# A change to a kernel

A Trainium2 kernel in Tile for eight cores. Each change is traced through the code before it is run; then its result is given, and at the end why.

## The inputs

From the reference program:

~~~python
D_MODEL = 2048
BATCH = 1
SEQ = 512
DEPTH = 1
CHUNK = 64
N_META = 16
SSM_WIDTH = D_MODEL // 2
SSM_GROUP = 16
SSM_GROUPS = SSM_WIDTH // SSM_GROUP
SSM_STATE = 64
SB_WIDTH = D_MODEL // 2
SB_HEADS = 8
SB_HEAD_DIM = SB_WIDTH // SB_HEADS
Q_BLOCK = 128
IN_WIDTH = 2 * SSM_WIDTH + 4 * SB_WIDTH
DEEPNORM_ALPHA = (2.0 * DEPTH) ** 0.25
DEEPNORM_BETA = (8.0 * DEPTH) ** -0.25
LN_EPS = 1e-5
DT_MIN = 1e-3
DT_MAX = 1e-1
kernel_name = "hybrid_s5_stickbreaking_gated_deepnorm"
~~~

The reference program's inputs, by name, type and shape, before any split over the cores:

~~~text
x: bfloat16 [1, 512, 2048]
meta_tokens: bfloat16 [16, 2048]
w_in: bfloat16 [1, 2048, 6144]
ssm_lambda_re: bfloat16 [1, 64, 64]
ssm_lambda_im: bfloat16 [1, 64, 64]
ssm_log_dt: bfloat16 [1, 64]
ssm_b_re: bfloat16 [1, 64, 64, 16]
ssm_b_im: bfloat16 [1, 64, 64, 16]
ssm_c_re: bfloat16 [1, 64, 16, 64]
ssm_c_im: bfloat16 [1, 64, 16, 64]
ssm_d: bfloat16 [1, 64, 16]
w_glu: bfloat16 [1, 1024, 2048]
b_glu: bfloat16 [1, 2048]
w_branch_ssm: bfloat16 [1, 1024, 2048]
w_branch_sb: bfloat16 [1, 1024, 2048]
w_gate: bfloat16 [1, 2048, 4096]
b_gate: bfloat16 [1, 4096]
w_out: bfloat16 [1, 2048, 2048]
ln_gain: bfloat16 [1, 2048]
ln_bias: bfloat16 [1, 2048]
~~~

## The kernel

This version passes the check below.

~~~python
import math
import concourse.bass as bass
from concourse import mybir
BF = mybir.dt.bfloat16
F32 = mybir.dt.float32
AF = mybir.ActivationFunctionType
OP = mybir.AluOpType
ALL = ("core_a", "core_b", "hbm")
ALPHA = 2.0 ** 0.25
EPS = 1e-5
TWO_PI = 2.0 * math.pi
C1 = 6.28125
C2 = TWO_PI - C1
MAGIC = 12582912.0
PI_SAFE = 3.1415925
NCH = 65
def input_shard_spec():
    return {
        "x": (None, None, ALL),
        "meta_tokens": (None, ALL),
        "ssm_lambda_re": (None, ALL, None),
        "ssm_lambda_im": (None, ALL, None),
        "ssm_log_dt": (None, ALL),
        "ssm_b_re": (None, ALL, None, None),
        "ssm_b_im": (None, ALL, None, None),
        "ssm_c_re": (None, ALL, None, None),
        "ssm_c_im": (None, ALL, None, None),
        "ssm_d": (None, ALL, None),
        "w_branch_ssm": (None, None, ALL),
        "w_branch_sb": (None, None, ALL),
        "w_out": (None, None, ALL),
        "ln_gain": (None, ALL),
        "ln_bias": (None, ALL),
    }
def kernel(tc, ins, outs):
    nc = tc.nc
    x = ins["x"]
    out = outs[0]
    w_in = ins["w_in"]
    V, S, G, PE, SP = nc.vector, nc.scalar, nc.gpsimd, nc.tensor, nc.sync
    groups = [list(range(8))]
    with (
        tc.sbuf_pool(name="wt", bufs=1) as wt,
        tc.sbuf_pool(name="ac", bufs=1) as ac,
        tc.sbuf_pool(name="tm", bufs=2) as tm,
        tc.psum_pool(name="mm", bufs=3) as mm,
        tc.psum_pool(name="aux", bufs=3) as aux,
        tc.psum_pool(name="px", bufs=1) as px,
    ):
        z_all = ac.tile([128, 8, 512], BF, name="z_all")
        s_all = ac.tile([128, 8, 512], BF, name="s_all")
        o_all = ac.tile([128, 8, 512], BF, name="o_all")
        xT = ac.tile([128, 8, 2, 528], BF, name="xT")
        xpiece = [(c, a, b) for c in range(2) for a, b in ((16, 272), (272, 528))]
        shared = [z_all, s_all, o_all]
        cc_guard = tc.collective(replica_groups=groups, shared_outs=[t[:] for t in [*shared, xT]], sems=len(shared) + 5)
        cc = cc_guard.__enter__()
        if True:
            sem_of = {id(t): s for t, s in zip(shared, cc.sems)}
            def allgather(dst, src):
                s = sem_of[id(dst)]
                inc = cc.remote_dma_broadcast_einops(dst[:], src, remote_sem=s, repeat="R p f -> S p R f")
                cc.wait_inc(s, inc, acquire=[dst[:]])
            xc = ac.tile([128, 4, 256], BF, name="xc")
            xv = x[0].rearrange("(t p) d -> p t d", p=128)
            S.dma_start(out=xc[:, 0:2, :], in_=xv[:, 0:2, :])
            SP.dma_start(out=xc[:, 2:4, :], in_=xv[:, 2:4, :])
            pid = nc.partition_id()
            ms = tc.manual_schedule(engines={mybir.EngineType.DVE, mybir.EngineType.Pool, mybir.EngineType.PE, mybir.EngineType.Activation, mybir.EngineType.SP})
            ms.__enter__()
            pp_guard = tc.sbuf_pool(name="pp", bufs=1)
            pp = pp_guard.__enter__()
            zero = ac.tile([128, 528], BF, name="zero")
            V.memset(zero[:], 0.0)
            ident = ac.tile([128, 128], BF, name="ident")
            G.memset(ident[:], 0.0)
            G.affine_select(
                out=ident[:], in_=ident[:], compare_op=OP.not_equal, fill=1.0, base=0, pattern=[[-1, 128]],
                channel_multiplier=1,
            )
            swp = ac.tile([128, 128], BF, name="swp")
            V.tensor_copy(swp[:, 0:64], ident[:, 64:128])
            V.tensor_copy(swp[:, 64:128], ident[:, 0:64])
            sgn = ac.tile([128, 1], F32, name="sgn")
            V.memset(sgn[0:64], 1.0)
            V.memset(sgn[64:128], -1.0)
            blk = ac.tile([128, 8, 16], BF, name="blk")
            G.memset(blk[:], 1.0)
            G.affine_select(
                out=blk[:], in_=blk[:], compare_op=OP.is_ge, fill=0.0, base=0, pattern=[[-16, 8], [0, 16]],
                channel_multiplier=1,
            )
            G.affine_select(
                out=blk[:], in_=blk[:], compare_op=OP.is_ge, fill=0.0, base=15, pattern=[[16, 8], [0, 16]],
                channel_multiplier=-1,
            )
            emask = [ac.tile([128, 1], F32, name=f"emask{e}") for e in range(2)]
            for e in range(2):
                V.tensor_reduce(
                    out=emask[e][:], in_=blk[:].rearrange("p (q e) c -> p q e c", e=2)[:, :, e, 0:1],
                    axis=mybir.AxisListType.XY, op=OP.max,
                )
            nio = ac.tile([128, NCH], F32, name="nio")
            G.iota(nio[:], pattern=[[1, NCH]], base=0, channel_multiplier=0, allow_small_or_imprecise_dtypes=True)
            mt_sb = ac.tile([16, 256], BF, name="mt_sb")
            w6 = [(pp if i in (0, 2, 3) else wt).tile([128, 16, 128], BF, name=f"w6_{i}") for i in range(6)]
            def load_w6(i, c):
                SP.dma_start(
                    out=w6[i][:].rearrange("p (r c) n -> p r c n", c=2)[:, :, c, :],
                    in_=w_in[0, :, bass.ds(pid * 128 + i * 1024, 128)].rearrange(
                        "(r c p) n -> p r c n", p=128, c=2
                    )[:, :, c, :],
                )
            nat = pp.tile([16, 128], BF, name="nat")
            natb = pp.tile([7, 128], BF, name="natb")
            ldt = ac.tile([128, 8], BF, name="ldt")
            bs1 = pp.tile([128, 8, 16], BF, name="bs1")
            cn1 = pp.tile([128, 128], BF, name="cn1")
            cn2 = pp.tile([128, 128], BF, name="cn2")
            br = ins["ssm_b_re"][0].rearrange("g p c -> p g c")
            bi = ins["ssm_b_im"][0].rearrange("g p c -> p g c")
            cr = ins["ssm_c_re"][0].rearrange("g c p -> (g c) p")
            ci = ins["ssm_c_im"][0].rearrange("g c p -> (g c) p")
            wg = wt.tile([128, 16, 2, 256], BF, name="wg")
            def load_wg(i, c):
                SP.dma_start(
                    out=wg[:].rearrange("p (r c) i n -> p r c i n", c=2)[:, :, c, i, :],
                    in_=ins["w_gate"][0, :, bass.ds(pid * 256 + i * 2048, 256)].rearrange(
                        "(r c p) n -> p r c n", p=128, c=2
                    )[:, :, c, :],
                )
            S.dma_start(out=nat[0:8, 0:64], in_=ins["ssm_lambda_re"][0])
            S.dma_start(out=nat[8:16, 0:64], in_=ins["ssm_lambda_im"][0])
            S.dma_start(out=ldt[:], in_=ins["ssm_log_dt"][0].partition_broadcast(128))
            S.dma_start(out=mt_sb[:], in_=ins["meta_tokens"][:, :])
            load_w6(0, 0)
            SP.dma_start(out=bs1[0:64], in_=br)
            SP.dma_start(out=bs1[64:128], in_=bi)
            SP.dma_start(out=cn1[:, 0:64], in_=cr)
            SP.dma_start(out=cn1[:, 64:128], in_=ci)
            load_wg(0, 0)
            load_w6(0, 1)
            SP.dma_start(
                out=natb[0:2, :],
                in_=ins["b_glu"].rearrange("o (i c) -> (o i) c", i=2)[:, bass.ds(pid * 128, 128)],
            )
            for i in range(2):
                SP.dma_start(
                    out=natb[2 + 2 * i : 4 + 2 * i, :],
                    in_=ins["b_gate"][0, bass.ds(pid * 256 + i * 2048, 256)].rearrange("(h p) -> h p", p=128),
                )
            SP.dma_start(out=natb[6:7, :], in_=ins["ssm_d"].rearrange("o g c -> o (g c)"))
            load_wg(0, 1)
            for i in (2, 3, 4, 5, 1):
                load_w6(i, 0)
                load_w6(i, 1)
            wl = wt.tile([128, 8, 2, 128], BF, name="wl")
            for i in range(2):
                SP.dma_start(
                    out=wl[:, :, i, :],
                    in_=ins["w_glu"][0, :, bass.ds(pid * 128 + i * 1024, 128)].rearrange("(k p) c -> p k c", p=128),
                )
            load_wg(1, 0)
            load_wg(1, 1)
            wbb = wt.tile([128, 8, 256], BF, name="wbb")
            SP.dma_start(out=wbb[:], in_=ins["w_branch_sb"][0].rearrange("(k p) c -> p k c", p=128))
            wbs = wt.tile([128, 8, 256], BF, name="wbs")
            SP.dma_start(out=wbs[:], in_=ins["w_branch_ssm"][0].rearrange("(k p) c -> p k c", p=128))
            wo = wt.tile([128, 16, 256], BF, name="wo")
            SP.dma_start(out=wo[:], in_=ins["w_out"][0].rearrange("(k p) c -> p k c", p=128))
            gain = ac.tile([128, 256], BF, name="gain")
            SP.dma_start(out=gain[:], in_=ins["ln_gain"][0].partition_broadcast(128))
            beta = ac.tile([128, 256], BF, name="beta")
            SP.dma_start(out=beta[:], in_=ins["ln_bias"][0].partition_broadcast(128))
            mine = ac.tile([128, 2, 528], BF, name="mine")
            warm = aux.tile([128, 512], F32, name="aux", tag="aux")
            def warm_up(n):
                for _ in range(n):
                    PE.matmul(warm[:], lhsT=zero[:, 0:128], rhs=zero[:, 0:512], start=True, stop=True)
            pu = mm.tile([128, 512], F32, name="mm", tag="mm")
            pm = px.tile([128, 3, 16], F32, name="pm")
            WT = [ac.tile([128, 8, 128], BF, name=f"WT{e}") for e in range(2)]
            CP = ac.tile([128, 8, 8, 32], BF, name="CP")
            MT = ac.tile([128, 8, 128], BF, name="MT")
            COS = ac.tile([128, 8, NCH], F32, name="COS")
            SSIN = ac.tile([128, 8, NCH], F32, name="SSIN")
            RD = ac.tile([128, 8, NCH], F32, name="RD")
            W = pp.tile([128, 8, 128], BF, name="W")
            X1b = pp.tile([128, 128], BF, name="X1b")
            CW = pp.tile([128, 8, 128], BF, name="CW")
            par = ac.tile([128, 16], F32, name="par")
            bia = ac.tile([128, 7], F32, name="bia")
            hbias = ac.tile([128, 5], F32, name="hbias")
            def small(name, n=8):
                return ac.tile([128, n], F32, name=name)
            ra = pp.tile([128, 8, NCH], F32, name="ra")
            ka = pp.tile([128, 8, NCH], F32, name="ka")
            hpi = ac.tile([128, 1], F32, name="hpi")
            V.memset(hpi[:], math.pi / 2)
            def prep():
                pt = aux.tile([128, 24], BF, name="aux", tag="aux")
                PE.transpose(pt[:, 0:16], nat[:], ident[0:16, 0:16])
                V.tensor_copy(par[:], pt[:, 0:16])
                LR, LI = par[:, 0:8], par[:, 8:16]
                DT = small("DT")
                S.activation(DT[:], ldt[:], AF.Exp)
                yield
                xl = small("xl")
                th = small("th")
                V.tensor_tensor(th[:], LI, DT[:], OP.mult)
                V.tensor_tensor(xl[:], LR, DT[:], OP.mult)
                mag = small("mag")
                S.activation(mag[:], xl[:], AF.Exp)
                r8 = small("r8")
                S.activation(r8[:], xl[:], AF.Exp, scale=8.0)
                kt = small("kt")
                rth = small("rth")
                den = small("den")
                t8 = small("t8")
                V.tensor_scalar(kt[:], th[:], 1.0 / TWO_PI, MAGIC, OP.mult, OP.add)
                V.tensor_tensor(den[:], LR, LR, OP.mult)
                V.tensor_scalar(kt[:], kt[:], -MAGIC, None, OP.add)
                V.tensor_tensor(t8[:], LI, LI, OP.mult)
                V.scalar_tensor_tensor(rth[:], kt[:], -C1, th[:], OP.mult, OP.add)
                V.tensor_tensor(den[:], den[:], t8[:], OP.add)
                V.scalar_tensor_tensor(rth[:], kt[:], -C2, rth[:], OP.mult, OP.add)
                V.reciprocal(den[:], den[:])
                V.tensor_scalar(rth[:], rth[:], PI_SAFE, -PI_SAFE, OP.min, OP.max)
                V.scalar_tensor_tensor(kt[:], rth[:], -1.0, rth[:], OP.mult, OP.max)
                yield
                sn = small("sn")
                cs = small("cs")
                S.activation(cs[:], kt[:], AF.Sin, scale=-1.0, bias=hpi[:])
                S.activation(sn[:], rth[:], AF.Sin)
                pbs = aux.tile([128, 8, 16], F32, name="aux", tag="aux")
                PE.matmul(pbs[:], lhsT=swp[:], rhs=bs1[:], start=True, stop=True)
                p8 = small("p8")
                k8 = small("k8")
                PR = ac.tile([128, 9, 8], F32, name="PR")
                PI = ac.tile([128, 9, 8], F32, name="PI")
                V.tensor_scalar(k8[:], rth[:], 8.0 / TWO_PI, MAGIC, OP.mult, OP.add)
                V.memset(PR[:, 0, :], 1.0)
                V.memset(PI[:, 0, :], 0.0)
                V.tensor_scalar(k8[:], k8[:], -MAGIC, None, OP.add)
                bs2 = pp.tile([128, 8, 16], F32, name="bs2")
                V.tensor_scalar(bs2[:], pbs[:], sgn[:], -1.0, OP.mult, OP.mult)
                V.scalar_tensor_tensor(p8[:], rth[:], 8.0 / TWO_PI, k8[:], OP.mult, OP.subtract)
                G.tensor_tensor(
                    ra[:], p8[:].unsqueeze(2).to_broadcast([128, 8, NCH]),
                    nio[:].unsqueeze(1).to_broadcast([128, 8, NCH]), OP.mult,
                )
                G.tensor_scalar(ka[:], ra[:], MAGIC, None, OP.add)
                G.tensor_scalar(ka[:], ka[:], -MAGIC, None, OP.add)
                G.tensor_tensor(ra[:], ra[:], ka[:], OP.subtract)
                S.activation(SSIN[0:64], ra[0:64], AF.Sin, scale=2.0 * PI_SAFE)
                S.activation(SSIN[64:128], ra[64:128], AF.Sin, scale=-2.0 * PI_SAFE)
                S.activation(ka[:], ra[:], AF.Abs)
                S.activation(COS[:], ka[:], AF.Sin, scale=-TWO_PI, bias=hpi[:])
                V.tensor_copy(cn2[:, 0:64], cn1[:, 64:128])
                V.tensor_copy(cn2[:, 64:128], cn1[:, 0:64])
                yield
                V.tensor_tensor(PR[:, 1, :], mag[:], cs[:], OP.mult)
                V.tensor_tensor(PI[:, 1, :], mag[:], sn[:], OP.mult)
                nr = small("nr")
                fr = small("fr")
                fi = small("fi")
                w4 = ac.tile([128, 4, 8], F32, name="w4")
                ft = [
                    lambda: V.tensor_scalar(nr[:], PR[:, 1, :], -1.0, None, OP.add),
                    lambda: V.tensor_tensor(w4[:, 0, :], PI[:, 1, :], LI, OP.mult),
                    lambda: V.tensor_tensor(w4[:, 1, :], PI[:, 1, :], LR, OP.mult),
                    lambda: V.tensor_tensor(w4[:, 2, :], nr[:], LR, OP.mult),
                    lambda: V.tensor_tensor(w4[:, 3, :], nr[:], LI, OP.mult),
                    lambda: V.tensor_tensor(fr[:], w4[:, 2, :], w4[:, 0, :], OP.add),
                    lambda: V.tensor_tensor(fi[:], w4[:, 1, :], w4[:, 3, :], OP.subtract),
                    lambda: V.tensor_tensor(fr[:], fr[:], den[:], OP.mult),
                    lambda: V.tensor_tensor(fi[:], fi[:], den[:], OP.mult),
                ]
                tq = [ac.tile([128, 4, 8], F32, name=f"tq{i}") for i in range(4)]
                for m in (1, 2, 4):
                    br_ = PR[:, m : m + 1, :].to_broadcast([128, m, 8])
                    bi_ = PI[:, m : m + 1, :].to_broadcast([128, m, 8])
                    ar_, ai_ = PR[:, 1 : m + 1, :], PI[:, 1 : m + 1, :]
                    for t_, a_, b_ in ((0, ar_, br_), (1, ai_, bi_), (2, ar_, bi_), (3, ai_, br_)):
                        V.tensor_tensor(tq[t_][:, 0:m, :], a_, b_, OP.mult)
                    for f_ in ft[:2]:
                        f_()
                    V.tensor_tensor(PR[:, m + 1 : 2 * m + 1, :], tq[0][:, 0:m, :], tq[1][:, 0:m, :], OP.subtract)
                    V.tensor_tensor(PI[:, m + 1 : 2 * m + 1, :], tq[2][:, 0:m, :], tq[3][:, 0:m, :], OP.add)
                    for f_ in ft[2:3]:
                        f_()
                    ft = ft[3:]
                X1 = ac.tile([128, 8, 16], F32, name="X1")
                X2 = pp.tile([128, 8, 16], F32, name="X2")
                xt = [pp.tile([128, 8, 16], F32, name=f"xt{i}") for i in range(2)]
                fr_b = fr[:].unsqueeze(2).to_broadcast([128, 8, 16])
                fi_b = fi[:].unsqueeze(2).to_broadcast([128, 8, 16])
                V.tensor_tensor(X1[:], bs1[:], fr_b, OP.mult)
                V.tensor_tensor(xt[0][:], bs2[:], fi_b, OP.mult)
                V.tensor_tensor(X2[:], bs2[:], fr_b, OP.mult)
                V.tensor_tensor(xt[1][:], bs1[:], fi_b, OP.mult)
                V.tensor_tensor(X1[:], X1[:], xt[0][:], OP.add)
                V.tensor_tensor(X2[:], X2[:], xt[1][:], OP.subtract)
                wa = pp.tile([128, 8, 8, 16], F32, name="wa")
                wb = pp.tile([128, 8, 8, 16], F32, name="wb")
                sh4 = [128, 8, 8, 16]
                V.tensor_tensor(
                    wa[:], PR[:, 7::-1, :].unsqueeze(3).to_broadcast(sh4), X1[:].unsqueeze(1).to_broadcast(sh4), OP.mult
                )
                V.tensor_tensor(
                    wb[:], PI[:, 7::-1, :].unsqueeze(3).to_broadcast(sh4), X2[:].unsqueeze(1).to_broadcast(sh4), OP.mult
                )
                V.tensor_tensor(
                    W[:].rearrange("p j (g c) -> p j g c", c=16), wa[:], wb[:], OP.add
                )
                V.tensor_copy(X1b[:], X1[:].rearrange("p g c -> p (g c)"))
                yield
                pc = aux.tile([128, 2, 128], BF, name="aux", tag="aux")
                PE.transpose(pc[:, 0, :], cn1[:], ident[:])
                PE.transpose(pc[:, 1, :], cn2[:], ident[:])
                Y1 = pp.tile([128, 8, 16], F32, name="Y1")
                Y2 = pp.tile([128, 8, 16], F32, name="Y2")
                V.tensor_scalar(Y1[:].rearrange("p g c -> p (g c)"), pc[:, 0, :], sgn[:], None, OP.mult)
                V.tensor_scalar(Y2[:].rearrange("p g c -> p (g c)"), pc[:, 1, :], -1.0, None, OP.mult)
                ca = pp.tile([128, 8, 9, 16], F32, name="ca")
                cb = pp.tile([128, 8, 9, 16], F32, name="cb")
                sh9 = [128, 8, 9, 16]
                G.tensor_tensor(
                    ca[:], PR[:].rearrange("p k g -> p g k").unsqueeze(3).to_broadcast(sh9),
                    Y1[:].unsqueeze(2).to_broadcast(sh9), OP.mult,
                )
                G.tensor_tensor(
                    cb[:], PI[:].rearrange("p k g -> p g k").unsqueeze(3).to_broadcast(sh9),
                    Y2[:].unsqueeze(2).to_broadcast(sh9), OP.mult,
                )
                yield
                V.tensor_copy(RD[:], r8[:].unsqueeze(2).to_broadcast([128, 8, NCH]))
                V.memset(RD[:, :, 0:1], 0.0)
                V.tensor_tensor(
                    CW[:].rearrange("p g (k c) -> p g k c", c=16), ca[:, :, 0:8, :], cb[:, :, 0:8, :], OP.add
                )
                yield
                for e in range(2):
                    G.tensor_tensor(
                        CP[:].rearrange("p (q e) j m -> p q e j m", e=2)[:, :, e, :, 16 * e : 16 * e + 16],
                        ca[:].rearrange("p (q e) k c -> p q e k c", e=2)[:, :, e, 1:9, :],
                        cb[:].rearrange("p (q e) k c -> p q e k c", e=2)[:, :, e, 1:9, :],
                        OP.add,
                    )
            def own_transposed(i):
                c, a, b = xpiece[i]
                pxt = aux.tile([128, 256], BF, name="aux", tag="aux")
                for t in range(2):
                    PE.transpose(
                        pxt[:, t * 128 : 128 + t * 128], xc[:, 2 * (i % 2) + t, c * 128 : (c + 1) * 128], ident[:]
                    )
                return mine[:, c, a:b], pxt[:]
            def send_own(k, dst, src):
                s = cc.sems[len(shared) + k]
                inc = cc.remote_dma_broadcast_einops(dst, src, remote_sem=s, repeat=SEND[len(src.shape)])
                cc.wait_inc(s, inc, acquire=[dst])
            SEND = {2: "R p f -> S p R f", 3: "R p c f -> S p R c f"}
            def send_piece(i):
                c, a, b = xpiece[i]
                send_own(i, xT[:, :, c, a:b], mine[:, c, a:b])
            def partial(p, wslice, c, h, r0=0, r1=8):
                t0, n = (0, 512) if h is None else (256 * h, 256)
                for r in range(r0, r1):
                    PE.matmul(
                        p[:, t0 : t0 + n], lhsT=wslice(2 * r + c), rhs=xT[:, r, c, 16 + t0 : 16 + t0 + n],
                        start=(c == 0 and not h and r == 0), stop=(c == 1 and h != 0 and r == 7),
                        skip_group_check=True,
                    )
            def proj(wslice):
                p = mm.tile([128, 512], F32, name="mm", tag="mm")
                partial(p, wslice, 0, None)
                partial(p, wslice, 1, None)
                return p
            def meta(i, wi):
                for k in range(16):
                    PE.matmul(
                        pm[:, i, :], lhsT=w6[wi][:, k, :], rhs=xT[:, k // 2, k % 2, 0:16], start=k == 0, stop=k == 15
                    )
            u_sb = ac.tile([128, 528], BF, name="u_sb")
            q_sb = ac.tile([128, 512], BF, name="q_sb")
            k_sb = ac.tile([128, 528], BF, name="k_sb")
            gt = [[ac.tile([128, 512], F32, name=f"gt0{h}") for h in range(2)], [None, None]]
            def wu(k):
                return w6[0][:, k, :]
            def wgate(i, h):
                return lambda k: wg[:, k, i, h * 128 : (h + 1) * 128]
            warm_up(5)
            V.tensor_copy(*own_transposed(0))
            V.tensor_copy(*own_transposed(2))
            V.tensor_copy(nat[0:16, 64:128], nat[0:16, 0:64])
            send_piece(0)
            steps = prep()
            next(steps)
            warm_up(2)
            next(steps)
            for i in (1, 3):
                o_, p_ = own_transposed(i)
                S.activation(o_, p_, AF.Copy)
            pmt = aux.tile([128, 2, 16], BF, name="aux", tag="aux")
            for c in range(2):
                PE.transpose(pmt[:, c, :], mt_sb[:, c * 128 : (c + 1) * 128], ident[0:16, 0:16])
            S.activation(mine[:, :, 0:16], pmt[:], AF.Copy)
            for i in (1, 2, 3):
                send_piece(i)
            send_own(4, xT[:, :, :, 0:16], mine[:, :, 0:16])
            next(steps)
            next(steps)
            pg0 = [mm.tile([128, 512], F32, name="mm", tag="mm") for h in range(2)]
            V.memset(CP[:], 0.0)
            for tk in range(2):
                partial(pu, wu, 0, tk)
                for h in range(2):
                    partial(pg0[h], wgate(0, h), 0, tk)
            next(steps)
            ptb = aux.tile([128, 24], BF, name="aux", tag="aux")
            PE.transpose(ptb[:, 0:7], natb[:], ident[0:7, 0:7])
            S.activation(bia[:], ptb[:, 0:7], AF.Copy)
            S.activation(hbias[:], ptb[:, 1:6], AF.Copy, scale=0.5)
            partial(pu, wu, 1, 0)
            partial(pu, wu, 1, 1)
            meta(0, 0)
            S.activation(u_sb[:, 16:528], pu[:], AF.Copy)
            S.activation(u_sb[:, 0:16], pm[:, 0, :], AF.Copy)
            for hf in range(2):
                pw = aux.tile([128, 4, 128], BF, name="aux", tag="aux")
                for j in range(4):
                    PE.transpose(pw[:, j, :], W[:, 4 * hf + j, :], ident[:])
                V.tensor_scalar(WT[0][:, 4 * hf : 4 * hf + 4, :], pw[:], emask[0][:], None, OP.mult)
                S.activation(WT[1][:, 4 * hf : 4 * hf + 4, :], pw[:], AF.Copy, scale=emask[1][:])
            partial(pg0[0], wgate(0, 0), 1, None)
            S.activation(gt[0][0][:], pg0[0][:], AF.Tanh, scale=0.5, bias=hbias[:, 1:2])
            next(steps)
            next(steps, None)
            uv = u_sb[:].rearrange("p (n j) -> p n j", j=8)
            Sb = ac.tile([128, 8, NCH], BF, name="Sb")
            g0 = ac.tile([128, 8, NCH], F32, name="g0")
            g1 = ac.tile([128, 8, NCH], F32, name="g1")
            St = [aux.tile([128, 2, NCH], F32, name="aux", tag="aux") for q in range(3)]
            St.append(mm.tile([128, 2, NCH], F32, name="mm", tag="mm"))
            for e in range(2):
                for j in range(8):
                    for q in range(4):
                        PE.matmul(
                            St[q][:, e, :], lhsT=WT[e][32 * q : 32 * q + 32, j, :],
                            rhs=uv[32 * q : 32 * q + 32, 0:NCH, j], start=j == 0, stop=j == 7,
                        )
            for q in range(4):
                S.activation(Sb[:, 2 * q : 2 * q + 2, :], St[q][:], AF.Copy)
                V.tensor_tensor(g0[:, 2 * q : 2 * q + 2, :], St[q][:], COS[:, 2 * q : 2 * q + 2, :], OP.mult)
            partial(pg0[1], wgate(0, 1), 1, None)
            S.activation(gt[0][1][:], pg0[1][:], AF.Tanh, scale=0.5, bias=hbias[:, 2:3])
            for hf in range(2):
                pr = aux.tile([128, 4, 128], F32, name="aux", tag="aux")
                for g in range(4):
                    PE.matmul(pr[:, g, :], lhsT=X1b[:], rhs=CW[:, 4 * hf + g, :], start=True, stop=True)
                V.tensor_tensor(
                    MT[:].rearrange("p d (g c) -> p d g c", c=16)[:, :, 4 * hf : 4 * hf + 4, :],
                    pr[:].rearrange("p g (d c) -> p d g c", c=16),
                    blk[:, 4 * hf : 4 * hf + 4, :].unsqueeze(1).to_broadcast([128, 8, 4, 16]),
                    OP.mult,
                )
            V.scalar_tensor_tensor(MT[:, 0, :], ident[:], bia[:, 6:7], MT[:, 0, :], OP.mult, OP.add)
            pq = mm.tile([128, 512], F32, name="mm", tag="mm")
            partial(pq, lambda k: w6[2][:, k, :], 0, None)
            for hf in range(2):
                sw = aux.tile([128, 4, NCH], F32, name="aux", tag="aux")
                PE.matmul(sw[:], lhsT=swp[:], rhs=Sb[:, 4 * hf : 4 * hf + 4, :], start=True, stop=True)
                V.tensor_tensor(g1[:, 4 * hf : 4 * hf + 4, :], sw[:], SSIN[:, 4 * hf : 4 * hf + 4, :], OP.mult)
            py = px.tile([128, 64, 8], F32, name="py", tag="py")
            for d in range(8):
                PE.matmul(
                    py[:, :, d:8], lhsT=MT[:, d, :], rhs=uv[:, 2:66, 0 : 8 - d], start=d == 0, stop=False,
                    skip_group_check=True,
                )
            V.tensor_tensor(g0[:], g0[:], g1[:], OP.add)
            flat = "p g n -> p (g n)"
            V.tensor_tensor_scan(
                g1[:].rearrange(flat), RD[:].rearrange(flat), g0[:].rearrange(flat), 0.0, OP.mult, OP.add
            )
            Pt = ac.tile([128, 8, 64], BF, name="Pt")
            Qt = ac.tile([128, 8, 64], BF, name="Qt")
            V.tensor_tensor(Qt[:], g1[:, :, 1:NCH], SSIN[:, :, 1:NCH], OP.mult)
            V.tensor_tensor(Pt[:], g1[:, :, 1:NCH], COS[:, :, 1:NCH], OP.mult)
            partial(pq, lambda k: w6[2][:, k, :], 1, None)
            S.activation(q_sb[:], pq[:], AF.Copy)
            pk = mm.tile([128, 512], F32, name="mm", tag="mm")
            partial(pk, lambda k: w6[3][:, k, :], 0, None)
            ph = aux.tile([128, 8, 64], F32, name="aux", tag="aux")
            PE.matmul(ph[:], lhsT=swp[:], rhs=Qt[:], start=True, stop=False)
            PE.matmul(ph[:], lhsT=ident[:], rhs=Pt[:], start=False, stop=True)
            Hb = ac.tile([128, 8, 64], BF, name="Hb")
            S.activation(Hb[:], ph[:], AF.Copy)
            partial(pk, lambda k: w6[3][:, k, :], 1, None)
            meta(1, 3)
            S.activation(k_sb[:, 16:528], pk[:], AF.Copy)
            S.activation(k_sb[:, 0:16], pm[:, 1, :], AF.Copy)
            for j in range(8):
                for g in range(8):
                    q = g // 2
                    PE.matmul(
                        py[32 * q : 32 * q + 32, :, j], lhsT=CP[:, g, j, :], rhs=Hb[:, g, :], start=False,
                        stop=(g % 2 == 1), skip_group_check=True, tile_position=(0, 32 * q),
                    )
            z_sb = ac.tile([128, 512], BF, name="z_sb")
            S.activation(z_sb[:], py[:].rearrange("p n j -> p (n j)"), AF.Gelu_apprx_tanh)
            allgather(z_all, z_sb[:])
            pp_guard.__exit__(None, None, None)
            lp_guard = tc.sbuf_pool(name="lp", bufs=1, reuse_waits="tile")
            lp = lp_guard.__enter__()
            pv = proj(lambda k: w6[4][:, k, :])
            meta(2, 4)
            vT = lp.tile([128, 640], BF, name="vT")
            V.memset(vT[:, 528:640], 0.0)
            S.activation(vT[:, 16:528], pv[:], AF.Copy, scale=2.0)
            S.activation(vT[:, 0:16], pm[:, 2, :], AF.Copy, scale=2.0)
            tts = []
            att = lp.tile([128, 1344], F32, name="att")
            a0 = 0
            for i in range(4):
                K = 144 + 128 * i
                tt = att[:, a0 : a0 + K]
                a0 += K
                tts.append(tt)
                for c0 in range(0, K, 264):
                    c1 = min(K, c0 + 264) if K > 400 else K
                    if c0 and K <= 400:
                        break
                    pz = aux.tile([128, 512], F32, name="aux", tag="aux")
                    PE.matmul(
                        pz[:, 0 : c1 - c0], lhsT=q_sb[:, i * 128 : (i + 1) * 128], rhs=k_sb[:, c0:c1],
                        start=True, stop=True,
                    )
                    S.activation(tt[:, c0:c1], pz[:, 0 : c1 - c0], AF.Tanh, scale=0.5 / math.sqrt(128.0))
                G.affine_select(
                    out=tt[:, K - 128 : K], in_=tt[:, K - 128 : K], compare_op=OP.is_gt, fill=-1.0, base=0,
                    pattern=[[-1, 128]], channel_multiplier=1,
                )
            ats = []
            for i in range(4):
                K = 144 + 128 * i
                nb = i + 2
                tt = tts[i]
                V.tensor_scalar(tt[:, 0:K], tt[:, 0:K], -0.5, 0.5, OP.mult, OP.add)
                it = tm.tile([128, 529], F32, name="att_i")
                V.memset(it[:, K : K + 1], 1.0)
                V.tensor_tensor_scan(
                    it[:, 0:K][:, ::-1], tt[:, 0:K][:, ::-1], zero[:, 0:K], 1.0,
                    OP.mult, OP.add,
                )
                at = lp.tile([128, nb * 128], BF, name=f"att_a{i}")
                ats.append(at)
                G.memset(at[:, K : nb * 128], 0.0)
                V.tensor_tensor(at[:, 0:K], it[:, 1 : K + 1], it[:, 0:K], OP.subtract)
            v_sb = lp.tile([128, 5, 128], BF, name="v_sb")
            pvt = aux.tile([128, 5, 128], BF, name="aux", tag="aux")
            for b in range(5):
                PE.transpose(pvt[:, b, :], vT[:, b * 128 : (b + 1) * 128], ident[:])
            S.activation(v_sb[:], pvt[:], AF.Copy)
            pg = proj(lambda k: w6[5][:, k, :])
            tg2 = lp.tile([128, 512], F32, name="tg2", tag="tga")
            S.activation(tg2[:], pg[:], AF.Tanh, scale=0.5)
            sgb = lp.tile([128, 512], F32, name="sgb", tag="tgb")
            V.scalar_tensor_tensor(sgb[:], tg2[:], 1.0, pg[:], OP.add, OP.mult)
            po = px.tile([128, 64, 8], F32, name="po", tag="py")[:].rearrange("p n j -> p (n j)")
            aTs = []
            def transpose_weights(i):
                nb = i + 2
                pat = aux.tile([128, 5, 128], BF, name="aux", tag="aux")
                for b in range(nb):
                    PE.transpose(pat[:, b, :], ats[i][:, b * 128 : (b + 1) * 128], ident[:])
                aT = lp.tile([128, nb, 128], BF, name=f"att_aT{i}")
                S.activation(aT[:], pat[:, 0:nb, :], AF.Copy)
                aTs.append(aT)
            pg1 = mm.tile([128, 512], F32, name="mm", tag="mm")
            for i in range(3):
                transpose_weights(i)
            partial(pg1, lambda k: w6[1][:, k, :], 0, None)
            transpose_weights(3)
            partial(pg1, lambda k: w6[1][:, k, :], 1, None)
            tg1 = lp.tile([128, 512], F32, name="tg1", tag="tga")
            S.activation(tg1[:], pg1[:], AF.Tanh, scale=0.5)
            for i in range(4):
                nb = i + 2
                for b in range(nb):
                    PE.matmul(
                        po[:, i * 128 : (i + 1) * 128], lhsT=v_sb[:, b, :], rhs=aTs[i][:, b, :], start=b == 0,
                        stop=b == nb - 1,
                    )
            ob = lp.tile([128, 512], BF, name="ob")
            V.tensor_tensor(ob[:], po, sgb[:], OP.mult)
            allgather(o_all, ob[:])
            sgs = lp.tile([128, 512], F32, name="sgs")
            V.scalar_tensor_tensor(sgs[:], tg1[:], 1.0, pg1[:], OP.add, OP.mult)
            pb = mm.tile([128, 512], F32, name="mm", tag="mm")
            for r in range(8):
                PE.matmul(pb[:], lhsT=wl[:, r, 1, :], rhs=z_all[:, r, :], start=r == 0, stop=r == 7)
            tB = lp.tile([128, 512], F32, name="tB", tag="tga")
            S.activation(tB[:], pb[:], AF.Tanh, scale=0.5, bias=hbias[:, 0:1])
            V.scalar_tensor_tensor(tB[:], tB[:], 1.0, sgs[:], OP.add, OP.mult)
            pa = mm.tile([128, 512], F32, name="mm", tag="mm")
            for r in range(8):
                PE.matmul(pa[:], lhsT=wl[:, r, 0, :], rhs=z_all[:, r, :], start=r == 0, stop=r == 7)
            s_sb = lp.tile([128, 512], BF, name="s_sb")
            V.scalar_tensor_tensor(s_sb[:], pa[:], bia[:, 0:1], tB[:], OP.add, OP.mult)
            allgather(s_all, s_sb[:])
            for h in range(2):
                gt[1][h] = lp.tile([128, 512], F32, name=f"gt1{h}")
            def gate1(c0, c1):
                for h in range(2):
                    p = mm.tile([128, 512], F32, name="mm", tag="mm")
                    for k in range(16):
                        PE.matmul(
                            p[:, 0 : c1 - c0], lhsT=wgate(1, h)(k), rhs=xT[:, k // 2, k % 2, 16 + c0 : 16 + c1],
                            start=k == 0, stop=k == 15,
                        )
                    S.activation(
                        gt[1][h][:, c0:c1], p[:, 0 : c1 - c0], AF.Tanh, scale=0.5, bias=hbias[:, 3 + h : 4 + h]
                    )
            m2 = [lp.tile([128, 512], F32, name=f"m2_{h}") for h in range(2)]
            def branch_sb(c0, c1):
                for h in range(2):
                    p = mm.tile([128, 512], F32, name="mm", tag="mm")
                    for r in range(8):
                        PE.matmul(
                            p[:, 0 : c1 - c0], lhsT=wbb[:, r, h * 128 : (h + 1) * 128], rhs=o_all[:, r, c0:c1],
                            start=r == 0, stop=r == 7,
                        )
                    V.scalar_tensor_tensor(
                        m2[h][:, c0:c1], gt[1][h][:, c0:c1], 1.0, p[:, 0 : c1 - c0], OP.add, OP.mult
                    )
            pieces = [(128 * t, 128 * t + 128) for t in range(4)]
            mx = [lp.tile([128, 2, c1 - c0], BF, name=f"mx{c0}") for c0, c1 in pieces]
            m_all = [lp.tile([128, 8, 2, c1 - c0], BF, name=f"m_all{c0}") for c0, c1 in pieces]
            st_all = [lp.tile([128, 8, 6], F32, name=f"st_all{i}") for i in range(4)]
            f_all = [lp.tile([128, 8, 256], BF, name=f"f_all{i}") for i in range(4)]
            shared2 = [*m_all, *st_all, *f_all]
            cc_guard.__exit__(None, None, None)
            with tc.collective(replica_groups=groups, shared_outs=[t[:] for t in shared2], sems=len(shared2) + 1) as cc:
                sem_of.update({id(t): s for t, s in zip(shared2, cc.sems)})
                def branch_ssm(i):
                    c0, c1 = pieces[i]
                    n = c1 - c0
                    for h in range(2):
                        p = mm.tile([128, 512], F32, name="mm", tag="mm")
                        for r in range(8):
                            PE.matmul(
                                p[:, 0:n], lhsT=wbs[:, r, h * 128 : (h + 1) * 128], rhs=s_all[:, r, c0:c1],
                                start=r == 0, stop=r == 7,
                            )
                        t_ = tm.tile([128, 256], F32, name="m1")
                        V.scalar_tensor_tensor(t_[:, 0:n], gt[0][h][:, c0:c1], 1.0, p[:, 0:n], OP.add, OP.mult)
                        V.tensor_tensor(mx[i][:, h, :], t_[:, 0:n], m2[h][:, c0:c1], OP.add)
                    s = sem_of[id(m_all[i])]
                    inc = cc.remote_dma_broadcast_einops(
                        m_all[i][:].rearrange("p r h t -> p r (h t)"), mx[i][:].rearrange("p h t -> p (h t)"),
                        remote_sem=s, repeat="R p f -> S p R f",
                    )
                    cc.wait_inc(s, inc, acquire=[m_all[i][:]])
                warm_rs = lp.tile([128, 1], F32, name="warm_rs")
                nhalf = lp.tile([128, 1], F32, name="nhalf")
                V.memset(nhalf[:], -0.5)
                epst = lp.tile([128, 1], F32, name="epst")
                V.memset(epst[:], EPS / (ALPHA * ALPHA))
                hh = att[:, 0:1024].rearrange("p (t c) -> p t c", t=4)
                fin = lp.tile([128, 4, 256], BF, name="fin")
                def finish(t):
                    mv = tm.tile([128, 2], F32, name="mv")
                    V.bn_aggr(mv[:], st_all[t][:].rearrange("p r s -> p (r s)"))
                    rs = tm.tile([128, 1], F32, name="rs")
                    if t:
                        S.activation(rs[:], mv[:, 1:2], AF.Sqrt, bias=epst[:])
                    else:
                        V.tensor_scalar(rs[:], mv[:, 1:2], EPS / (ALPHA * ALPHA), None, OP.add)
                        G.tensor_tensor(rs[:], rs[:], nhalf[:], OP.pow)
                    n_ = tm.tile([128, 256], F32, name="nrm")
                    V.scalar_tensor_tensor(n_[:], hh[:, t, :], mv[:, 0:1], gain[:], OP.subtract, OP.mult)
                    if t:
                        V.reciprocal(rs[:], rs[:])
                    V.scalar_tensor_tensor(fin[:, t, :], n_[:], rs[:], beta[:], OP.mult, OP.add)
                    parts = [(0, 128, SP)] if t < 3 else [(0, 64, SP), (64, 128, S)]
                    for n, (a, b, eng) in enumerate(parts):
                        s = cc.sems[len(shared2)] if n else sem_of[id(f_all[t])]
                        inc = cc.remote_dma_broadcast_einops(
                            f_all[t][a:b], fin[a:b, t, :], remote_sem=s, repeat="R p f -> S p R f"
                        )
                        cc.wait_inc(s, inc, acquire=[f_all[t][a:b]])
                        eng.dma_start(
                            out=out[0, t * 128 + a : t * 128 + b, :],
                            in_=f_all[t][a:b].rearrange("p r c -> p (r c)"),
                        )
                def project(t):
                    i = next(j for j, (c0, c1) in enumerate(pieces) if c0 <= 128 * t < c1)
                    o0 = 128 * t - pieces[i][0]
                    p = mm.tile([128, 512], F32, name="mm", tag="mm")
                    for r in range(8):
                        for h in range(2):
                            PE.matmul(
                                p[:, 0:256], lhsT=m_all[i][:, r, h, o0 : o0 + 128],
                                rhs=wo[:, 2 * r + h, :], start=(r == 0 and h == 0), stop=(r == 7 and h == 1),
                            )
                    V.scalar_tensor_tensor(hh[:, t, :], p[:, 0:256], 0.125 / ALPHA, xc[:, t, :], OP.mult, OP.add)
                    bst = tm.tile([128, 6], F32, name="bst")
                    V.bn_stats(bst[:], hh[:, t, :])
                    allgather(st_all[t], bst[:])
                gate1(0, 256)
                branch_sb(0, 256)
                branch_ssm(0)
                branch_ssm(1)
                gate1(256, 384)
                branch_sb(256, 384)
                project(0)
                branch_ssm(2)
                gate1(384, 512)
                finish(0)
                S.activation(warm_rs[:], epst[:], AF.Sqrt)
                branch_sb(384, 512)
                branch_ssm(3)
                project(1)
                project(2)
                finish(1)
                project(3)
                finish(2)
                finish(3)
                ms.__exit__(None, None, None)
            lp_guard.__exit__(None, None, None)
~~~

## The check

Each version is built for the chip and then run in the instruction-level simulator with its race detector on. The run must end, and the outputs must be finite and agree with the reference within bounds. A version can fail by a data race, a semaphore race, a deadlock, NaN or inf, wrong values, a read of memory that it has not written, or a refusal by the build. The simulator fills memory that was never written with NaN and refuses most reads of bytes that still belong to an earlier tile. Tile gives a tile its slot at its first write; tiles of one tag take their slots in the order in which the code first writes them, while other ready work may be reordered; a deadlock over slots is found when the kernel is built. The race detector takes semaphore waits and drains, with what follows from them, as order. Queue order serves between TensorE's matmuls and transposes, except in the row-tile case below; on another engine it does not order a compute instruction's write after an earlier compute instruction's read, whatever the distance. It also counts as data races, when nothing orders them, two engines on one PSUM bank and 32-partition quadrant, reads included; two matmuls from different row tiles of one tiling mode into one bank and quadrant; and two Pool instructions in which different Q7 cores both read or both write the same 16 partitions, the cores being counted from each operand's start partition. A wait on an engine's compute instruction covers its earlier compute instructions. Most reads of SBUF or PSUM bytes last written under another tensor's name are refused, padding included.

## Change 1, to the kernel above

~~~diff
--- before.py
+++ after.py
@@ -1,6 +1,7 @@
 import math
 import concourse.bass as bass
 from concourse import mybir
+from concourse.replica_groups import CoreAddress, get_dma_mask_from_physical, logical_to_physical_core_id
 BF = mybir.dt.bfloat16
 F32 = mybir.dt.float32
 AF = mybir.ActivationFunctionType
@@ -32,6 +33,12 @@
         "ln_gain": (None, ALL),
         "ln_bias": (None, ALL),
     }
+def route_to_rank0(arm):
+    rank = arm.logical % 8
+    phys = [logical_to_physical_core_id(arm.logical - rank + r, arm.node_id_4) for r in range(8)]
+    masks = [get_dma_mask_from_physical(p, phys[0]) for p in phys]
+    dst = CoreAddress.from_physical(phys[0])
+    return rank, dst.pnc, dst.rid, masks
 def kernel(tc, ins, outs):
     nc = tc.nc
     x = ins["x"]
@@ -682,17 +689,18 @@
                     if t:
                         V.reciprocal(rs[:], rs[:])
                     V.scalar_tensor_tensor(fin[:, t, :], n_[:], rs[:], beta[:], OP.mult, OP.add)
-                    parts = [(0, 128, SP)] if t < 3 else [(0, 64, SP), (64, 128, S)]
-                    for n, (a, b, eng) in enumerate(parts):
-                        s = cc.sems[len(shared2)] if n else sem_of[id(f_all[t])]
-                        inc = cc.remote_dma_broadcast_einops(
-                            f_all[t][a:b], fin[a:b, t, :], remote_sem=s, repeat="R p f -> S p R f"
+                    s = sem_of[id(f_all[t])]
+                    for arm in tc.SwitchCoreId([mybir.EngineType.Pool], n=128):
+                        rank, pnc, rid, masks = route_to_rank0(arm)
+                        cc.remote_dma(
+                            f_all[t][:, rank, :], fin[:, t, :], remote_sem=s, pid=pnc, routing_id=rid,
+                            dma_engine_mask=masks[rank],
                         )
-                        cc.wait_inc(s, inc, acquire=[f_all[t][a:b]])
-                        eng.dma_start(
-                            out=out[0, t * 128 + a : t * 128 + b, :],
-                            in_=f_all[t][a:b].rearrange("p r c -> p (r c)"),
-                        )
+                        if rank == 0:
+                            cc.wait_inc(s, sum(m.bit_count() for m in masks), acquire=[f_all[t][:]])
+                    SP.dma_start(
+                        out=out[0, t * 128 : (t + 1) * 128, :], in_=f_all[t][:].rearrange("p r c -> p (r c)")
+                    )
                 def project(t):
                     i = next(j for j, (c0, c1) in enumerate(pieces) if c0 <= 128 * t < c1)
                     o0 = 128 * t - pieces[i][0]
~~~

### Trace

1. Hunks in order.
 - Import: three routing names, used only at build.
 - `route_to_rank0(arm)`: pure Python. It computes rank, core number, routing id and eight engine masks. It touches no buffer.
 - `finish(t)`: the broadcast of `fin` into `f_all[t]` on all eight cores becomes one `cc.remote_dma` per core, inside `tc.SwitchCoreId([Pool], n=128)`. The destination is `f_all[t][:, rank, :]`. The wait on `sem_of[id(f_all[t])]` now stands under `if rank == 0:`. The store to `out` becomes one 128-row SP DMA for every t. `cc.sems[len(shared2)]`, formerly the second semaphore for t = 3, is no longer used.
 - No tile, tag, PSUM bank or pool size changes.

2. Routing by hand.
 - For `arm.logical` = 0, rank = 0, and phys holds logical 0..7 translated.
 - For 5, rank = 5, `arm.logical - rank` = 0, giving the same list and the same `phys[0]`.
 - For 127, rank = 7, base 120.
 - Every core in a group of eight therefore names the same destination and computes the same `masks`. `masks[rank]` is the mask from that rank to rank 0. Is the shift in base wrong for a second group? No, `arm.logical - rank` rounds down to a multiple of 8.

3. Shapes. `f_all[t]` is [128, 8, 256] BF, and `f_all[t][:, rank, :]` is [128, 256]. `fin[:, t, :]` is [128, 256] BF. They match, without a cast. Column block r of row p is rank r's 256 channels, and `"p r c -> p (r c)"` gives 2048 columns, the same layout that `repeat="R p f -> S p R f"` gave. For t = 0 the store covers rows 0..127; for t = 3 it covers 384..511. Nothing goes outside `out`.

4. Semaphore count on rank 0. Each of the eight senders raises rank 0's semaphore for `f_all[t]`, and rank 0 waits for `sum(m.bit_count() for m in masks)`.
 - Is the count one per engine in the mask? The Trainium skill's DMA page says that each participating engine's last descriptor posts its own strongly ordered +1 after that engine's data, so a sum over engines is a sensible full count.
 - Whether `remote_dma` adds exactly one per mask bit is inside a library body that is not printed.
 - Each t has its own semaphore, so transfers of different t do not share one. No semaphore race is visible.

5. Order on rank 0. `fin[:, t, :]` is written by `V.scalar_tensor_tensor(fin[:, t, :], ...)`, and the remote DMA reads that slice, a dependence through the tile that Tile tracks. The wait carries `acquire=[f_all[t][:]]`, and the SP store reads `f_all[t][:]`, so on rank 0 the store has a producer: the acquired bytes after the full count. The old half-tile waits for t = 3 are gone, but the new wait covers all 128 partitions. Rank 0 closes.

6. Order on ranks 1 to 7, with rank 5 and t = 0 as the middle trip. The arm taken is one with `rank == 5`. It sends `fin[:, 0, :]` to slot 5 of rank 0's `f_all[0]`. `if rank == 0:` is false when that arm is built, so the arm contains no wait. Does anything else write rank 5's own `f_all[0]`?
 - The destination core is `phys[0]` in every arm, so no sender names rank 5.
 - The earlier `remote_dma_broadcast_einops` into `f_all[t][a:b]`, which reached all cores, was removed together with its `cc.wait_inc`.
 - No memset of `f_all` exists. The other lines with the name are its `lp.tile` creation, the list `shared2` and `sem_of`.
 So none of the 8 × 256 elements per partition is ever written on rank 5.

7. What reads those bytes there? `SP.dma_start(out=out[0, t * 128 : (t + 1) * 128, :], in_=f_all[t][:]...)` stands after the `for arm` loop, at the indentation of the loop and not under `rank == 0`. SP is not among the switched engines `[mybir.EngineType.Pool]`. It is therefore issued on all eight cores. On rank 5 it reads 4096 bytes per partition of `f_all[0]` that nobody wrote, and again for t = 1, 2, 3. The same holds on ranks 1 to 7.

8. What do those bytes hold? `lp` was opened after `pp` closed, and may take its space.
 - `pp`: three `w6` at 4096 make 12288. `nat`, `natb`, `bs1`, `cn1`, `cn2` and `X1b` make 1536; `W` and `CW` 4096; `ra` and `ka` 4160; `bs2`, `X2`, `xt`, `Y1` and `Y2` 3072; `wa` and `wb` 8192; `ca` and `cb` 9216. The total is 42560 bytes.
 - `lp` before `f_all` holds about 23 KB of attention and gate tiles and 16384 of `m_all`, plus the statistics and possibly `gt1`, `m2` and `mx`. `f_all` thus starts near or past the end of the old `pp` bytes, depending on allocation order.
 - In the overlap the read meets bytes last written under `pp` names and is refused. Beyond it the memory is NaN fill or an earlier owner's. Either way it is a read of unwritten memory; NaN in `out` would be the same fault seen later.

9. Could the read be harmless because only rank 0's `out` is compared? The lines deciding which cores' outputs are compared are not shown. The read itself still happens on seven cores and is of the kind the check names, even if the value is then dropped. This uncertainty leaves some chance of a pass.

10. Hang? Only rank 0 waits, and all eight cores send to it, each under an arm that exists for its logical id below 128. The sends wait on the local `fin`. No cycle appears. The unused `cc.sems[len(shared2)]` is never waited on.

11. Pool neighbours. For t = 0, `G.tensor_tensor(rs[:], rs[:], nhalf[:], OP.pow)` precedes the switch, and `fin` depends on it through V. The switch can only follow later; that costs time, not correctness.

12. Weighing. Routing, shapes and rank 0's wait hold as printed. The certain fault is the unconditional SP store on ranks 1 to 7 from an `f_all[t]` that lost its only writer, first met at `finish(0)`. It should show as a read of unwritten or foreign bytes; NaN in an output is the second choice. A pass remains possible only if the other cores' reads and outputs go unexamined.

Verdict before the run: it reads memory that it has not written, or goes out of bounds (chance of passing: 20 in 100).

### Result

The version read memory that it had not written, or went out of bounds.

~~~text
concourse.bass_interp.WorkerFailure: Worker process crashed during simulation: 3 (exit code 1), 4 (exit code 1), 5 (exit code 1), 6 (exit code 1)
Worker 3 raised RuntimeError: Attempt to read data for sbuf tensor f_all0_992 (id: 140) accessed memory that's uninitialized
(The other workers' errors are in this exception's `raised`, and on stderr.)
~~~

## Trying a fix

Steps 6 and 7 found it: worker 3, one of the ranks without a writer, reads `f_all0_992` (id 140), the `f_all[0]` of `finish(0)`, through the unconditional SP store. The store belongs in rank 0's arm, beside its wait; all four t share this one line.

~~~diff
--- before.py
+++ after.py
@@ -691,5 +691,5 @@
                     V.scalar_tensor_tensor(fin[:, t, :], n_[:], rs[:], beta[:], OP.mult, OP.add)
                     s = sem_of[id(f_all[t])]
-                    for arm in tc.SwitchCoreId([mybir.EngineType.Pool], n=128):
+                    for arm in tc.SwitchCoreId([mybir.EngineType.Pool, mybir.EngineType.SP], n=128):
                         rank, pnc, rid, masks = route_to_rank0(arm)
                         cc.remote_dma(
@@ -699,7 +699,8 @@
                         if rank == 0:
                             cc.wait_inc(s, sum(m.bit_count() for m in masks), acquire=[f_all[t][:]])
-                    SP.dma_start(
-                        out=out[0, t * 128 : (t + 1) * 128, :], in_=f_all[t][:].rearrange("p r c -> p (r c)")
-                    )
+                            SP.dma_start(
+                                out=out[0, t * 128 : (t + 1) * 128, :],
+                                in_=f_all[t][:].rearrange("p r c -> p (r c)"),
+                            )
                 def project(t):
                     i = next(j for j, (c0, c1) in enumerate(pieces) if c0 <= 128 * t < c1)
~~~

Only rank 0 now reads `f_all[t]`, after its own arm's full count, so no core reads unwritten bytes. No tile or space total changes. Rank 0's SP waits only for sends that depend on statistics already sent, so no cycle appears. New risks are the switch over two engines, a wrong mask count that the crash hid, and ranks 1 to 7 leaving `out` unwritten should the check examine it there. A pass is the likelier end. Chance of passing: 68 in 100.

The patched version passed the check.

The pass confirms that confining the store to rank 0's arm removes the read and that a switch over Pool and SP builds and ends; the patched version was not run on a chip. The fault is cured, with no wait added and the sends to rank 0 kept. Ranks 1 to 7 give up their store, so their `out` stays unwritten, which the check likely does not examine. The two edits were not tested apart.

## Why change 1 failed

The deciding rule is that a DMA's read of an SBUF tile never written is refused; it comes from the check's text and the message. Before the change, `remote_dma_broadcast_einops` filled `f_all[t]` on every core, and a `cc.wait_inc` there held each core's store until the data had landed. The message gives the tile and not the instruction, but the SP store is the only line that reads `f_all[t]`.

On a chip (not run) the same read would return stale bytes into output that nothing uses, while rank 0's data is unaffected.

The trace in hindsight. Steps 6 and 7 decided the case and hold. The sums in step 8 recount correctly: 42560 bytes for `pp`, about 23 KB and 16384 for `lp`.

Step 10 is false in "Only rank 0 waits": in the failing version the store comes after the join, which pads the other arms to the largest announced count, so it waits for that count on every core. No deadlock follows, because the padding brings ranks 1 to 7 to that count without any sender. In the patched version the store stands inside the arm, and only rank 0's store waits.

Step 4's count per mask bit rested on an unprinted body; the patched version's pass supports it in the simulator. Step 8's refusal over `pp` names was a guess; the message says uninitialized. Step 9's doubt is settled as to the read, which is refused on a core other than rank 0. As to the outputs, the patched version passes with no store to `out` on ranks 1 to 7, so those are likely not compared.

To carry over. When a broadcast to all cores is replaced by sends to one core, list every later read of the destination and check that each is confined to the core that still receives, or that something else writes those bytes first on every core that reads them. A wait under a rank test does not confine a store placed after the arms.
